# A change to a kernel

A Trainium2 kernel in raw Bass. Each change is traced through the code before it is run; then its result is given, and at the end why.

## The inputs

From the reference program:

~~~python
D_MODEL = 1024
BATCH = 1
SEQ = 512
DEPTH = 2
DEC_BATCH = 8
DEC_SEQ = 8
PAST_LEN = 4096
PAGE_SIZE = 128
D_MIX = D_MODEL
D_HALF = D_MIX // 2
LRU_HEADS = 8
LRU_HEAD_DIM = D_HALF // LRU_HEADS
LRU_CONV = 4
RG_C = 8.0
SC_CONV = 3
FFN_CONV = 3
D_FF = 2816
N_IN = 5 * D_HALF
EPS = 1e-6
kernel_name = "hybrid_rglru_shortconv_convffn_step"
_drawn_inputs = setup_inputs
def setup_inputs(seed: int = 0) -> dict:
    key = jax.random.key(seed)
    ks = iter(jax.random.split(key, 40))
    nrm = lambda shape, s: jax.random.normal(next(ks), shape, jnp.float32) * s
    d = {}
    d["x_prompt"] = nrm((BATCH, SEQ, D_MODEL), 1.0)
    d["x_sample"] = nrm((DEC_BATCH, DEC_SEQ, D_MODEL), 1.0)
    d["c_prompt"] = nrm((BATCH, D_MODEL), 1.0)
    d["c_sample"] = nrm((DEC_BATCH, D_MODEL), 1.0)
    d["state_lru_h"] = nrm((DEPTH, DEC_BATCH, D_HALF), 0.5)
    d["state_lru_conv"] = nrm((DEPTH, DEC_BATCH, LRU_CONV - 1, D_HALF), 0.5)
    d["state_sc_conv"] = nrm((DEPTH, DEC_BATCH, SC_CONV - 1, D_HALF), 0.5)
    d["state_ffn_conv"] = nrm((DEPTH, DEC_BATCH, FFN_CONV - 1, D_FF), 0.5)
    d["w_ada"] = nrm((DEPTH, D_MODEL, 6 * D_MODEL), 0.5 * D_MODEL ** -0.5)
    d["b_ada"] = nrm((DEPTH, 6 * D_MODEL), 0.01)
    d["norm1_g"] = 1.0 + nrm((DEPTH, D_MODEL), 0.01)
    d["norm2_g"] = 1.0 + nrm((DEPTH, D_MODEL), 0.01)
    d["w_in"] = nrm((DEPTH, D_MODEL, N_IN), D_MODEL ** -0.5)
    d["lru_conv_w"] = nrm((DEPTH, LRU_CONV, D_HALF), LRU_CONV ** -0.5)
    d["lru_conv_b"] = nrm((DEPTH, D_HALF), 0.01)
    d["lru_wa"] = nrm((DEPTH, LRU_HEADS, LRU_HEAD_DIM, LRU_HEAD_DIM), LRU_HEAD_DIM ** -0.5)
    d["lru_ba"] = nrm((DEPTH, D_HALF), 0.01)
    d["lru_wx"] = nrm((DEPTH, LRU_HEADS, LRU_HEAD_DIM, LRU_HEAD_DIM), LRU_HEAD_DIM ** -0.5)
    d["lru_bx"] = nrm((DEPTH, D_HALF), 0.01)
    u = jax.random.uniform(next(ks), (DEPTH, D_HALF), jnp.float32, 0.9, 0.999)
    a0 = u ** (1.0 / RG_C)
    d["lru_lambda"] = jnp.log(a0) - jnp.log1p(-a0)
    d["sc_conv_w"] = nrm((DEPTH, SC_CONV, D_HALF), SC_CONV ** -0.5)
    d["w_out"] = nrm((DEPTH, D_MIX, D_MODEL), D_MIX ** -0.5)
    d["ffn_w_up"] = nrm((DEPTH, D_MODEL, 2 * D_FF), D_MODEL ** -0.5)
    d["ffn_conv_w"] = nrm((DEPTH, FFN_CONV, D_FF), FFN_CONV ** -0.5)
    d["ffn_w_down"] = nrm((DEPTH, D_FF, D_MODEL), D_FF ** -0.5)
    d["final_g"] = 1.0 + nrm((D_MODEL,), 0.01)
    return d
def setup_inputs(seed=0):
    import zlib
    import numpy as np
    out = dict(_drawn_inputs(seed))
    spreads = {}
    factors = {'norm1_g': 3.772,
     'norm2_g': 26.719,
     'lru_ba': 43.319,
     'lru_bx': 30.467,
     'final_g': 31.062,
     'lru_conv_b': 4.554}
    for name, (base, spread) in spreads.items():
        noise = np.random.default_rng([zlib.crc32(name.encode()), seed]).standard_normal(out[name].shape)
        drawn = base * np.exp(spread * noise) if base else spread * noise
        out[name] = __import__('jax').numpy.asarray(drawn.astype(out[name].dtype))
    for name, factor in factors.items():
        out[name] = (out[name] * factor).astype(out[name].dtype)
    return out
~~~

## The kernel

This version passes the check below. Parts that the changes do not touch are left out, as marked.

~~~python
from contextlib import ExitStack
import concourse.bass as bass
from concourse import mybir
F32 = mybir.dt.float32
F32R = mybir.dt.float32r
ALU = mybir.AluOpType
ACT = mybir.ActivationFunctionType
P = 128
EPS = 1e-6
RG_C = 8.0
def hybrid_trunk_kernel(nc, a, o):
    L, D = a["w_ada"].shape[:2]
# ... lines 13 to 17 left out
    KX, KH, KF = D // P, DH // P, DFF // P
    HALF = (SEQ + NB * TS) // 2
    HP, HB = SEQ // 2, NB // 2
    HS = HALF - HP
# ... lines 22 to 30 left out
    V_FW, V_SH, V_SLC, V_SSC, V_SF, V_SP, V_NSP, VN = 108, 174, 206, 302, 366, 718, 722, 726
# ... lines 32 to 39 left out
    T_CS, T_HS, T_BS, T_GL, T_WOUT = 4, 8, 12, 16, 20
    T_UP, T_DN = [28, 48, 72], [40, 64, 88]
    TL, PL = 96, 48
    MOD_SH1, MOD_G1, MOD_SH2, MOD_SC2, MOD_G2 = 0, 16, 24, 32, 40
    MOD_SC1 = 8
    with ExitStack() as ctx:
        def sb(name, shape, dt=F32):
            return ctx.enter_context(nc.sbuf_tensor(name, shape, dt))
        def sem(name):
            return ctx.enter_context(nc.semaphore(name))
        X = sb("X", [P, KX, 2, HALF])
        NH = sb("norm_hi", [P, KX, 2, HALF], F32R)
        NL = sb("norm_lo", [P, KX, 2, HALF], F32R)
        MH = sb("mid_hi", [P, 8, 2, HALF], F32R)
        ML = sb("mid_lo", [P, 8, 2, HALF], F32R)
        RAW = sb("w_raw", [P, 2, 8, 256])
        WH = sb("w_hi", [P, 2, 8, 256], F32R)
        WL = sb("w_lo", [P, 2, 8, 256], F32R)
        AW = sb("ada_w", [P, 2048])
        CT = sb("silu_c", [P, KX, 32])
        VEC = sb("vec", [P, L, VN])
        CUR = sb("vec_now", [P, VN])
# ... lines 62 to 64 left out
        ADS = sb("ada_rows", [P, 512])
        BLK = sb("gate_w", [P, 2, KH, P])
        IDN = sb("ident", [P, P])
        ONE = sb("ones", [P, P])
        AVG = sb("avg", [P, P])
        EPST = sb("eps", [P, 1])
        STD = sb("std", [P, 6])
# ... lines 72 to 86 left out
        SQ0 = [NS[:, 0:TOK], CUR[:, 0:TOK]]
# ... lines 88 to 92 left out
        XROW = WORK[:, 0:6 * D].rearrange("p (a n) -> p a n", a=6)
# ... lines 94 to 99 left out
        PS = ctx.enter_context(nc.psum_tensor("ps", [P, 8, 512], F32))
        B_R, B_I, B_MISC, B_ADA = 4, 5, 6, 7
# ... lines 102 to 113 left out
        def slot(s):
            return PS[:, 2 * s:2 * s + 2, 0:HALF]
        def perseq(v):
            return v.rearrange("p (h b u) -> p h b u", h=2, u=1).broadcast_to([P, 2, HB, TS])
        def token_tiles():
            return [(i, i // 2, (i % 2) * P, P) if i < 4 else (i, i - 4, HP, HS) for i in range(6)]
        def half_tiles(h):
# ... lines 121 to 134 stand in the diff
        hi_half, lo_half = sem("hi_half"), sem("lo_half")
        psum_free = [sem("psum_free0"), sem("psum_free1")]
        raw_full = [sem("raw_full0"), sem("raw_full1")]
        hi_done, lo_done = sem("hi_done"), sem("lo_done")
        ada_w_full, ada_slices = sem("ada_w_full"), sem("ada_slices")
        ada_rows_ready, ada_cols_done, mod_ready = sem("ada_rows_ready"), sem("ada_cols_done"), sem("mod_ready")
        blk_full, gate_done, gate_read, xc_ready = sem("blk_full"), sem("gate_done"), sem("gate_read"), sem("xc_ready")
        lru_act, m2_ready, scan_ready = sem("lru_act"), sem("m2_ready"), sem("scan_ready")
        conv_out, gelu_out = sem("conv_out"), sem("gelu_out")
        lru_prod, prod_hi, mid_ready = sem("lru_prod"), sem("prod_hi"), sem("mid_ready")
        norm_f, norm_hi, norm_ready = sem("norm_f"), sem("norm_hi_ready"), sem("norm_ready")
        x_ready, sq_ready, acc_ready = sem("x_ready"), sem("sq_ready"), sem("acc_ready")
# ... lines 147 to 154 left out
        fg_in, y_cols, y_rows, y_out = sem("fg_in"), sem("y_cols"), sem("y_rows"), sem("y_out")
# ... lines 156 to 160 left out
        def ada_rounds(l):
            return ((l, 1), (l, 2), (l + 1, 0))[:3 if l < L - 1 else 2]
        def done(l, t):
            return l * TL + t + 5
        def read(l, t):
            return l * (TL // 2) + t // 2 + 2
# ... lines 167 to 183 left out
        def _(sp):
# ... lines 185 to 230 left out
            sp.wait_ge(lo_done, L * PL + 2)
            sp.dma_start(FGB, a["final_g"].rearrange("(u n) -> u n", u=1).broadcast_to([P, D])).then_inc(fg_in, 16)
            ys = o["y_sample"].rearrange("b t n -> (b t) n")
            for j, y in enumerate(Y_ORDER):
                i, h, t0, w = token_tiles()[y]
                sp.wait_ge(y_rows, j + 1)
# ... lines 237 to 240 left out
        def _(pool):
            pool.sem_inc(ns_stored, 1)
            nc.gpsimd.memset(IDN[:], 0.0).then_inc(pool_step, 1)
# ... lines 244 to 247 left out
            nc.gpsimd.memset(AVG[:], 1.0 / D).then_inc(ident_ready, 1)
            nc.gpsimd.memset(EPST[:], EPS).then_inc(ident_ready, 1)
# ... lines 250 to 278 left out
        def _(pe):
            T = nc.tensor
# ... lines 281 to 283 left out
            def chunk(i, s, k, xh, xl, start, stop):
                r, c = i // 2, (i % 2) * P
                for h in range(2):
# ... lines 287 to 289 left out
                    last = T.matmul(out, WL[:, r, k, c:c + P], xh[:, k, h, :], start=False, stop=stop)
                return last
            def tile(pair, i, xh, xl, order, ready=None, reads=1):
                if i % 2 == 0:
                    pe.wait_ge(lo_done, pair + (i // 2 + 3))
                pe.wait_ge(psum_free[i % 2], pair + (i // 2 + reads))
                for j, k in enumerate(order):
                    if ready is not None:
                        pe.wait_ge(ready[0], ready[1] + (j + 1))
                    last = chunk(i, i % 2, k, xh, xl, j == 0, j == len(order) - 1)
                last.then_inc(tile_done, 1)
# ... lines 301 to 305 left out
            def half_tiles_of_last_four(pair, m, after):
                for h in range(2):
                    for i in range(4):
                        if h == 0 and i % 2 == 0:
                            pe.wait_ge(lo_done, pair + (i // 2 + 3))
                        if i < 2:
                            pe.wait_ge(psum_free[i], pair + 1)
                        elif h == 0:
                            pe.wait_ge(half_free[i % 2], m * 2 - 3)
                        else:
                            pe.wait_ge(psum_free[i % 2], pair + 2)
                        for k in range(KX):
                            last = half_chunk(i, i % 2, k, h, MH, ML)
                            if k == KX - 1:
                                last.then_inc(tile_done if h else half_done, 1)
                            after(h, i, k)
            def first_quad(pair, m, after, last_bank):
                for h in range(2):
                    for tiles in ((0, 1), (2, 3)):
                        for k in range(KX):
                            if tiles[0] == 0 and k % 2 == 0:
                                pe.wait_ge(norm_ready, m * 8 - 8 + h * 4 + k // 2 + 1)
                            if h == 0 and k == 0:
                                pe.wait_ge(*((lo_half, m) if tiles[0] else (lo_done, pair + 3)))
                            if h == 0 and k == KX // 2 and tiles[0]:
                                pe.wait_ge(lo_done, pair + 4)
                            for i in tiles:
                                if k == 0 and i < 2 and h == 0 and m > 1:
                                    pe.wait_ge(half_free[i], m * 2 - 2)
                                if k == 0 and i < 2 and (h == 1 or m == 1):
                                    pe.wait_ge(psum_free[i], pair + 1)
                                if k == 0 and i == 3 and h == 1 and last_bank is not None:
                                    pe.wait_ge(*last_bank)
                                last = half_chunk(i, i, k, h, NH, NL)
                                if k == KX - 1 and h == 1:
                                    last.then_inc(tile_done, 1)
                            after(h, tiles[0], k)
            def ada_slice(n, k):
                src = EARLY[k][0] if n is None else AW
                if n is None:
                    pe.wait_ge(early_full[k], 16)
                else:
                    pe.wait_ge(ada_w_full, (n - KX) * 16 + 16)
                for g in range(4):
                    last = T.matmul(PS[32 * g:32 * g + 32, B_ADA, :], CT[:, k, :], src[:, g * 512:(g + 1) * 512],
                                    start=(k == 0), stop=(k == KX - 1))
                last.then_inc(ada_slices, 1)
            def ada_turn(m):
                pe.wait_ge(ada_rows_ready, m)
                for q in range(4):
                    last = T.transpose(PS[:, B_MISC, q * P:(q + 1) * P], ADS[:, q * P:(q + 1) * P], IDN[:])
                last.then_inc(ada_cols_done, 1)
# ... lines 358 to 364 stand in the diff
                pe.wait_ge(acc_ready, m * 2 + (h - 1))
                T.matmul(PS[:, B_R + h, 0:HALF], AVG[:], acc_of(m, h), start=True, stop=True).then_inc(stat_done, 1)
            def norm_spread(m, h):
                pe.wait_ge(diag_ready, h + 1)
                for t0, w, c in half_tiles(h):
                    last = T.matmul(PS[:, B_R + h, t0:t0 + w], ONE[0:w, :], DIAG0[0:w, c, 0:w],
                                    start=True, stop=True)
                last.then_inc(rs_done, 1)
            pe.wait_ge(ident_ready, 4)
            pe.wait_ge(c_in, 32)
            T.transpose(PS[:, B_MISC, 0:72], VROW[0:72, 14, :], IDN[0:72, 0:72]).then_inc(c_cols, 1)
            for i, h, t0, w in token_tiles():
# ... lines 377 to 379 left out
                for k in range(KX):
                    last = T.transpose(turned(i)[:, k, 0:w], XROW[0:w, i, k * P:(k + 1) * P], IDN[0:w, 0:w])
                last.then_inc(x_cols, 1)
            for h in range(2):
                norm_stats(1, h)
            pe.wait_ge(c_ready, 1)
            pe.wait_ge(std_ready, 2)
            for k in range(KX):
                ada_slice(None, k)
                if k == 2:
                    for l in range(L):
                        pe.wait_ge(v_in[l], 16 * NVEC)
                        if l == 0:
                            pe.wait_ge(x_copied, 3)
                            pe.wait_ge(x_moved, 3)
                        for i, n, b, c in VT:
# ... lines 396 to 438 stand in the diff
                            T.matmul(PS[:, b, :], BLK[:, m, c, :], XC[c][:, PADS:SB0], start=True, stop=True)
                            T.matmul(PS[:, B_MISC, m * NST_:(m + 1) * NST_], BLK[:, m, c, :],
                                     spad(XC[c])[:, :, PADS:SW], start=True, stop=True).then_inc(gate_done, 1)
                def norm_in_jobs(m, free):
                    def after(h, i, k):
                        if (h, i, k) == (1, 0, KX - 3):
                            pe.wait_ge(*free)
                            norm_mean(m, 0)
                    return after
                def norm_in_quad(m):
                    def after(h, i, k):
                        if (h, i, k) == (0, 0, KX - 2):
# ... lines 451 to 463 stand in the diff
                for g, K in enumerate(GROUPS):
# ... lines 465 to 472 stand in the diff
                                 (mid_ready, l * 30 + made) if i == 0 else None)
                            if g == 2 and i == 1:
                                pe.wait_ge(ns_ready, l + 1)
                                if l < L - 1:
                                    pe.wait_ge(mod_ready, l * 3 + 4)
                                for j, (c0, n) in enumerate(NST):
                                    last = T.transpose(PS[0:n, B_MISC if j < 4 else B_R, (j % 4) * P:(j % 4 + 1) * P],
                                                       NS[:, c0:c0 + n], IDN[:])
                                last.then_inc(ns_rows, 1)
                    made += K
                between = norm_in_jobs(l * 2 + 3, (ns_read, l * 6 + 6))
                if l < L - 1:
                    half_tiles_of_last_four(l * PL + T_DN[2] // 2 + 2, l * 2 + 3, between)
                    first_quad((l + 1) * PL, l * 2 + 3, norm_in_quad(l * 2 + 3), None)
            def after_last(h, i, k):
                if (h, i, k) == (1, 0, KX - 3):
                    pe.wait_ge(ns_read, L * 6)
                    norm_stats(L * 2 + 1, 0)
                if (h, i, k) == (1, 1, KX - 1):
                    y_tile(0)
                if (h, i, k) == (1, 2, KX // 2 - 1):
                    pe.wait_ge(std_ready, 4 * L + 1)
                    y_tile(1)
                if (h, i, k) == (1, 2, KX - 1):
# ... lines 497 to 506 stand in the diff
            vectors(act, 0, slice(0, 8))
            def split(l, n, q=0):
                s = n % 2
                act.wait_ge(raw_full[s], l * (8 * PL) + q * 16 + 16 * (n // 2 + 1))
                act.wait_ge(tile_done, l * TL + q * 4 + (2 * n + 2))
                A(WH[:, s], RAW[:, s], ACT.Copy).then_inc(hi_done, 1)
            def split_halves(l, n, part):
                s = n % 2
                if part == 0:
                    act.wait_ge(raw_full[s], l * (8 * PL) + 16 * (n // 2 + 1))
                    act.wait_ge(tile_done, l * TL + (2 * n + 2))
                    A(WH[:, s, 0:KX // 2], RAW[:, s, 0:KX // 2], ACT.Copy).then_inc(hi_half, 1)
                else:
                    A(WH[:, s, KX // 2:KX], RAW[:, s, KX // 2:KX], ACT.Copy).then_inc(hi_done, 1)
            def ada_rows(m, first=False):
                act.wait_ge(ada_slices, m * 8 + 1)
                if not first:
                    act.wait_ge(ada_cols_done, m - 1)
# ... lines 525 to 532 stand in the diff
                A(RS[h], PS[:, B_R + h, 0:HALF], ACT.Sqrt, bias=EPST[:]).then_inc(std_ready, 1)
            def square(e, i):
                act.wait_ge(x_ready, e * 12 + (i + 1))
                if i < 4:
                    A(halves(SQ[i % 2]), X[:, i], ACT.Square).then_inc(sq_ready, 1)
                else:
                    h = (i - 4) // 4
                    A(halves(SQ[i % 2])[:, h], X[:, 4 + i % 4, h], ACT.Square).then_inc(sq_ready, 1)
            def norm_round(m, sh, h, p):
# ... lines 542 to 545 left out
                    act.wait_ge(norm_ready, n - 1)
                for e in range(2):
                    k = 2 * p + e
                    ins = A(f[:, e, 0:HP], t[:, e, 0:HP], ACT.Identity, scale=GS[:, k, 0:1], bias=MOD[:, sh + k, 0:1])
                ins.then_inc(norm_p, 1)
# ... lines 551 to 557 stand in the diff
                root_mean(m, 0)
                square(e, 8)
                norm_round(m, sh, 0, 0)
                split(*split0)
                square(e, 9)
                norm_round(m, sh, 0, 1)
                norm_round(m, sh, 0, 2)
                square(e, 10)
                norm_round(m, sh, 0, 3)
# ... lines 567 to 573 stand in the diff
            act.wait_ge(c_cols, 1)
            A(SMALL[:, 0:72], PS[:, B_MISC, 0:72], ACT.Sigmoid).then_inc(c_sig, 1)
            act.preload_act_table(ACT.Sqrt)
            for i, h, t0, w in token_tiles():
                if i % 2:
                    act.wait_ge(x_cols, i + 1)
                    A(X[:, :, h, t0:t0 + w], turned(i)[:, :, 0:w], ACT.Copy).then_inc(x_copied, 1)
            act.wait_ge(x_copied, 3)
            act.wait_ge(x_moved, 3)
            for k in range(KX):
                if k >= 2:
                    act.wait_ge(dve_step, k + 2)
                A(halves(SQ0[k % 2]), X[:, k], ACT.Square).then_inc(sq_ready, 1)
            for h in range(2):
                std(1, h)
            for l in range(L):
                act.wait_ge(v_cols, l + 1)
                A(VEC[:, l, 0:366], PS[:, 4 - 4 * l, 0:366], ACT.Copy).then_inc(v_ready, 1)
                A(VEC[:, l, 366:718], PS[:, 5 - 4 * l, 0:352], ACT.Copy).then_inc(v_ready, 1)
            act.wait_ge(v_ready, 2 * L)
            for l in range(L):
                A(SMALL[:, 80 + 4 * l:84 + 4 * l], VEC[:, l, V_LAM:V_LAM + 4], ACT.Abs).then_inc(act_step, 1)
            act.wait_ge(act_step, L)
            A(SMALL[:, 88:96], SMALL[:, 80:88], ACT.Exp, scale=-1.0).then_inc(lam_e, 1)
            act.preload_act_table(ACT.Sqrt)
            split(0, 0)
            ada_rows(1, first=True)
            for part in range(2):
                split_halves(0, 1, part)
            for h in range(2):
                for p in range(4):
                    norm_round(1, MOD_SH1, h, p)
            for l in range(L):
                split(l, 2)
                for c in range(KH):
# ... lines 609 to 611 left out
                    A(pp(CIN[c % 2]), pr(slot(c)), ACT.Copy)
                    A(sp4(CIN[c % 2]), sm(slot(c)), ACT.Copy).then_inc(psum_free[c % 2], 1)
                split(l, 3)
                act.wait_ge(ns_stored, l + 1)
                for c in range(KH):
                    act.wait_ge(tile_done, done(l, T_CS + c))
                    A(pp(Z[c]), pr(slot(c % 2)), ACT.Copy)
                    A(sp4(Z[c]), sm(slot(c % 2)), ACT.Copy).then_inc(psum_free[c % 2], 1)
# ... lines 620 to 622 left out
                def gates(c):
# ... lines 624 to 626 left out
                    for m, (row, b, v) in enumerate(((TR, B_R, V_BA), (TI, B_I, V_BX))):
                        bias = CUR[:, v + c:v + c + 1]
                        A(row[:, PADS:SB0], PS[:, b, :], ACT.Sigmoid, bias=bias)
                        A(spad(row)[:, :, PADS:SW], PS[:, B_MISC, m * NST_:(m + 1) * NST_].rearrange("p (b t) -> p b t", t=TS),
                          ACT.Sigmoid, bias=bias).then_inc(gate_read, 1)
                    act.wait_ge(gate_read, l * 8 + (2 * c + 2))
                    A(TT[:, PADS:], TR[:, PADS:], ACT.Tanh, scale=CUR[:, V_SP + c:V_SP + c + 1])
                    A(TR[:, PADS:], TR[:, PADS:], ACT.Exp, scale=CUR[:, V_NSP + c:V_NSP + c + 1]).then_inc(lru_act, 1)
                def root(c):
                    act.wait_ge(m2_ready, l * 4 + (c + 1))
                    A(TT[:, PADS:], TT[:, PADS:], ACT.Sqrt).then_inc(lru_act, 1)
                def sc_round(c):
                    act.wait_ge(psum_free[c % 2], read(l, T_BS + c))
                    A(MH[:, 4 + c], halves(HID[c % 2]), ACT.Copy).then_inc(prod_hi, 1)
                gates(0)
                root(0)
                split(l, 6)
                ada_rows(l * 3 + 2)
                gates(1)
                root(1)
                split(l, 7)
                sc_round(0)
                split(l, 8)
# ... lines 650 to 653 left out
                split(l, 9)
# ... lines 655 to 657 left out
                for c in range(KH):
# ... lines 659 to 661 left out
                    A(CIN[c % 2][:, PADS:PADS + TOK].rearrange("p (h n) -> p h n", h=2), slot(c % 2),
                      ACT.Gelu_apprx_tanh).then_inc(psum_free[c % 2], 1)
                    if c == 1:
                        split(l, 10)
                    act.wait_ge(lru_prod, l * 4 + (c + 1))
                    A(MH[:, c], halves(HID[c % 2]), ACT.Copy).then_inc(prod_hi, 1)
                ada_rows(l * 3 + 3)
                split(l, 11)
                act.preload_act_table(ACT.Sqrt)
                for m in range(4):
# ... lines 672 to 681 stand in the diff
                        split(l, T_UP[g] // 2 + 1, q)
                    for e in range(2):
                        act.wait_ge(tile_done, l * TL + q * 4 + (T_UP[g] + e + 5))
                        A(pp(CIN[e]), pr(slot(e)), ACT.Copy)
                        A(sp4(CIN[e]), sm(slot(e)), ACT.Copy).then_inc(psum_free[e], 1)
                    split(l, T_UP[g] // 2 + 2, q)
                    for e in range(2):
                        act.wait_ge(conv_out, l * KF + q * 2 + (made + e + 1))
                        A(GE[e][:, PADS:], UC[e][:, PADS:], ACT.Gelu_apprx_tanh).then_inc(gelu_out, 1)
                    for e in range(2):
                        act.wait_ge(psum_free[e], l * PL + q * 2 + (T_UP[g] // 2 + 3))
                        A(MH[:, bass.ds(q * 2 + e, 1)].rearrange("p o h n -> p (o h) n"), halves(HID[e]), ACT.Copy)\
                            .then_inc(prod_hi, 1)
                made = 0
                for g, K in enumerate(GROUPS):
# ... lines 697 to 699 left out
                        up_quad(0, 0, 0, 2)
                    with act.Fori(1 if g == 0 else 0, K // 2) as q:
                        up_quad(g, q, made, 0)
                    nd = T_DN[g] // 2
                    split(l, nd + 1)
# ... lines 705 to 710 stand in the diff
                            square(l * 2 + 1, m)
                            if m % 2:
                                split(l, nd + 2 + m // 2)
                        act.wait_ge(ns_rows, l + 1)
                        for i, (c0, n) in enumerate(NST):
# ... lines 716 to 722 stand in the diff
            std(L * 2 + 1, 0)
            for i in range(8, 12):
                square(L * 2 - 1, i)
            std(L * 2 + 1, 1)
        @block.vector
        def _(dve):
# ... lines 729 to 737 left out
            dve.sem_inc(psum_free[0], 1)
            dve.sem_inc(psum_free[1], 1)
            def split(l, n, q=0):
                s = n % 2
                dve.wait_ge(hi_done, l * PL + q * 2 + (n + 1))
                V.tensor_tensor(WL[:, s], RAW[:, s], WH[:, s].bitcast(F32), ALU.subtract).then_inc(lo_done, 1)
            def split_half(m, l, n, part):
                s, k = n % 2, slice(0, KX // 2) if part == 0 else slice(KX // 2, KX)
                dve.wait_ge(*((hi_done, l * PL + (n + 1)) if part else (hi_half, m)))
# ... lines 747 to 753 left out
            def modulation(m, c0, bias):
                dve.wait_ge(ada_cols_done, m)
                out = MOD[:, c0:c0 + 16, :].rearrange("p (g q) j -> p g q j", g=4)
                src = PS[:, B_MISC, :].rearrange("p (q g j) -> p g q j", q=4, g=4)[:, :, :, 0:NJ]
                b = bias.rearrange("p (g q u) -> p g q u", g=4, u=1).broadcast_to([P, 4, 4, NJ])
                V.tensor_tensor(out, src, b, ALU.add).then_inc(mod_ready, 1)
            def gains(c0, v):
                step(V.tensor_scalar(GS[:], MOD[:, c0:c0 + KX, :], 1.0, None, ALU.add))
                g = CUR[:, v:v + KX].rearrange("p (k u) -> p k u", u=1).broadcast_to([P, KX, NJ])
# ... lines 763 to 767 left out
            def sum_square(e, i):
                dve.wait_ge(sq_ready, KX + e * 12 + (i + 1))
                if i < 4:
                    step(V.tensor_copy(ACC, SQ[0]) if i == 0 else V.tensor_tensor(ACC, ACC, SQ[i % 2], ALU.add))
                else:
                    h = (i - 4) // 4
                    acc = halves(ACC)[:, h]
                    ins = V.tensor_tensor(acc, acc, halves(SQ[i % 2])[:, h], ALU.add)
                    if i % 4 == 3:
                        ins.then_inc(acc_ready, 1)
                    else:
                        step(ins)
# ... lines 780 to 793 left out
            def normalise(m, sh, h, fill):
                n = m * 8 - 8 + h * 4
                rs = (PS[:, B_R + h, 0:HALF] if m == 1 else RS[h]).rearrange("p (u n) -> p u n", u=1).broadcast_to([P, 2, HALF])
                def scaled(p):
                    V.tensor_tensor(halves(T1[p % 2]), k_pair(X, p, h), rs, ALU.mult).then_inc(t1_ready, 1)
# ... lines 799 to 802 left out
                for p in range(5):
                    if p < 4:
                        f, t = sm(halves(HID[p % 2])), sm(halves(T1[p % 2]))
                        step(V.tensor_tensor(f, t, seqs(GS, p, h), ALU.mult))
                        V.tensor_tensor(f, f, seqs(MOD[:, sh:sh + KX], p, h), ALU.add).then_inc(norm_f, 1)
# ... lines 808 to 813 left out
            def residual(wait, s, xm, mod, free, signal=None):
# ... lines 815 to 818 left out
                V.tensor_tensor(tmp, sm(slot(s)), perseq(mod(1, NJ)), ALU.mult).then_inc(psum_free[s], 1)
                dve.wait_ge(psum_free[s], free)
# ... lines 821 to 825 left out
            def half_residual(l, e, t, c, i):
# ... lines 827 to 840 left out
                else:
                    ins.then_inc(psum_free[s], 1)
                    dve.wait_ge(psum_free[s], read(l, t + mm))
                xs = x[:, HP:HALF].rearrange("p (b t) -> p b t", t=TS)
                V.tensor_tensor(xs, xs, tmp, ALU.add).then_inc(x_ready, 1)
# ... lines 846 to 855 left out
            def end_and_norm(l, e, t, c, split0, split1, sh):
                m = e + 2
                end_of_first_half(l, e, t, c)
                def fill(p):
                    if p == 0:
                        half_residual(l, e, t, c, 9)
                    if p == 1:
                        split(*split0)
                    if p == 2:
                        sum_square(e, 8)
                        sum_square(e, 9)
                        half_residual(l, e, t, c, 10)
                    if p == 3:
                        half_residual(l, e, t, c, 11)
                        sum_square(e, 10)
                normalise(m, sh, 0, fill)
                sum_square(e, 11)
                split_half(m, *split1, 0)
                split_half(m, *split1, 1)
                inverse_root(m, 1)
                normalise(m, sh, 1, lambda p: None)
# ... lines 877 to 890 left out
            for i, h, t0, w in token_tiles():
                if i % 2 == 0:
                    dve.wait_ge(x_cols, i + 1)
                    V.tensor_copy(X[:, :, h, t0:t0 + w], turned(i)[:, :, 0:w]).then_inc(x_moved, 1)
# ... lines 895 to 934 left out
            for l in range(L):
# ... lines 936 to 939 left out
                for c in range(KH):
                    row, s = CIN[c % 2], c % 2
                    step(V.tensor_copy(spad(row)[:, :, 0:3], slc[:, :, :, c]))
                    dve.wait_ge(psum_free[s], read(l, c))
# ... lines 944 to 960 left out
                split(l, 4)
                split(l, 5)
                def c_times_h(c):
                    s = c % 2
                    dve.wait_ge(psum_free[s], read(l, T_CS + c))
                    dve.wait_ge(tile_done, done(l, T_HS + c))
                    V.tensor_tensor(pp(Z[c]), pp(Z[c]), pr(slot(s)), ALU.mult)
                    V.tensor_tensor(sp4(Z[c]), sp4(Z[c]), sm(slot(s)), ALU.mult).then_inc(psum_free[s], 1)
                    dve.wait_ge(psum_free[s], read(l, T_HS + c))
# ... lines 970 to 978 left out
                def lru_scan(c):
# ... lines 980 to 982 left out
                    h0 = CUR[:, V_SH:V_SH + 32].rearrange("p (b c) -> p b c", c=KH)
# ... lines 984 to 991 left out
                def sc_product(c):
                    s = c % 2
                    step(conv3(CIN[0], Z[c], lambda k: CUR[:, V_SW + 4 * k + c:V_SW + 4 * k + c + 1]))
                    dve.wait_ge(tile_done, done(l, T_BS + c))
                    product(HID[s], pp(CIN[0]), sp4(CIN[0]), slot(s), psum_free[s])
                def sc_low(c):
                    dve.wait_ge(prod_hi, l * 30 + (c + 1))
                    low(ML[:, 4 + c], halves(HID[c % 2]), MH[:, 4 + c], mid_ready)
                c_times_h(0)
                c_times_h(1)
                lru_m2(0)
                c_times_h(2)
                lru_scan(0)
                split(l, 6)
# ... lines 1006 to 1016 stand in the diff
                sc_product(2)
                lru_scan(2)
                sc_low(2)
                sc_product(3)
                split(l, 9)
# ... lines 1022 to 1024 left out
                for c in range(KH):
                    s = c % 2
                    dve.wait_ge(psum_free[s], read(l, T_GL + c))
                    gl = CIN[s][:, PADS:PADS + TOK].rearrange("p (h n) -> p h n", h=2)
                    product(HID[s], pp(XC[c]), sp4(XC[c]), gl, lru_prod)
                    if c == 1:
                        split(l, 10)
                    dve.wait_ge(prod_hi, l * 30 + (c + 5))
                    low(ML[:, c], halves(HID[s]), MH[:, c], mid_ready)
                split(l, 11)
# ... lines 1035 to 1048 stand in the diff
                ssf = CUR[:, V_SF:V_SF + 352].rearrange("p (b k m) -> p b k m", k=2, m=KF)
                nfs = NS[:, N_FS:N_FS + 352].rearrange("p (b k m) -> p b k m", k=2, m=KF)
                nfp = NS[:, N_FP:N_FP + 44].rearrange("p (k m) -> p k m", m=KF)
                def up_quad(g, q, made, v_slot):
                    if v_slot == 0:
                        split(l, T_UP[g] // 2 + 1, q)
                    for e in range(2):
                        row = CIN[e]
                        ch = bass.ds(q * 2 + (made + e), 1)
                        step(V.tensor_copy(spad(row)[:, :, 1:3], ssf[:, :, :, ch].rearrange("p b k o -> p b (k o)")))
                        dve.wait_ge(psum_free[e], l * PL + q * 2 + (T_UP[g] // 2 + 2))
                        V.tensor_copy(nfp[:, :, ch].rearrange("p k o -> p (k o)"), row[:, SB0 - 2:SB0])
                        V.tensor_copy(nfs[:, :, :, ch].rearrange("p b k o -> p b (k o)"), spad(row)[:, :, SW - 2:SW])
                        conv3(UC[e], row, lambda k: CUR[:, bass.ds(q * 2 + (V_FW + KF * k + made + e), 1)])\
                            .then_inc(conv_out, 1)
                        if e == (0 if v_slot else 1):
                            split(l, T_UP[g] // 2 + 2, q)
                    for e in range(2):
                        dve.wait_ge(tile_done, l * TL + q * 4 + (T_UP[g] + 2 + e + 5))
                        dve.wait_ge(gelu_out, l * KF + q * 2 + (made + e + 1))
                        product(HID[e], pp(GE[e]), sp4(GE[e]), slot(v_slot + e), psum_free[e])
                        dve.wait_ge(prod_hi, l * 30 + q * 2 + (8 + made + e + 1))
                        mid = bass.ds(q * 2 + e, 1)
                        low(ML[:, mid].rearrange("p o h n -> p (o h) n"), halves(HID[e]),
                            MH[:, mid].rearrange("p o h n -> p (o h) n"), mid_ready)
                made = 0
                for g, K in enumerate(GROUPS):
                    base, at, first = step.base, step.n, 0
                    if g == 0:
                        up_quad(0, 0, 0, 2)
                        first = 1
                        assert step.n == at + UP_STEPS
                    with dve.Fori(first, K // 2) as q:
                        step.base, step.n = base + at + q * UP_STEPS, 0
# ... lines 1083 to 1089 stand in the diff
                        base, at = step.base, step.n
                        with dve.Fori(0, 2) as q:
                            step.base, step.n = base + at + q * 4, 0
                            for e in range(4):
                                if e % 2 == 0:
                                    split(l, nd + 1 + e // 2, q)
                                residual(l * TL + q * 4 + (T_DN[g] + e + 5), e % 2,
                                         X[:, bass.ds(q * 4 + e, 1)].rearrange("p o h n -> p (o h) n"),
                                         lambda a_, b_, e=e: MOD[:, bass.ds(q * 4 + (MOD_G2 + e), 1), a_:b_]
                                         .rearrange("p o j -> p (o j)"),
                                         l * PL + q * 2 + (T_DN[g] // 2 + e // 2 + 2))
                            assert step.n == 4
                        step.base, step.n = base, at + 8
                    else:
                        V.tensor_copy(XTMP[:, 0, 0:1], NS[:, 0:1]).then_inc(ns_ready, 1)
                        dve.wait_ge(ns_ready, l + 1)
                        split(l, nd + 1)
                        if l < L - 1:
                            step(V.tensor_copy(CUR[:], VEC[:, l + 1, :]))
                            dve.wait_ge(mod_ready, l * 3 + 4)
                            gains(MOD_SC1, V_N1)
                        for m in range(4):
                            residual(done(l, T_DN[g] + m), m % 2, X[:, m], lambda a_, b_, m=m: MOD[:, MOD_G2 + m, a_:b_],
                                     read(l, T_DN[g] + m), x_ready)
                            if m:
                                sum_square(l * 2 + 1, m - 1)
                            if m % 2:
                                split(l, nd + 2 + m // 2)
                        if l < L - 1:
                            end_and_norm(l, l * 2 + 1, T_DN[g], MOD_G2, (l, PL), (l + 1, 1), MOD_SH1)
                    made += K
            def y_row(j):
                i, h, t0, w = token_tiles()[Y_ORDER[j]]
                dve.wait_ge(y_cols, j + 1)
                V.scalar_tensor_tensor(out=YROW[i][0:w].rearrange("p (b n) -> p b n", b=2),
                                       in0=PS[0:w, Y_BANK[j]:Y_BANK[j] + 2, :],
                                       scalar=RST[0:w, 3 * h + t0 // P:3 * h + t0 // P + 1],
                                       in1=FGB[0:w].rearrange("p (b n) -> p b n", b=2),
                                       op0=ALU.mult, op1=ALU.mult).then_inc(y_rows, 1)
            end = (L - 1, L * 2 - 1, T_DN[2], MOD_G2)
            end_of_first_half(*end)
            dve.wait_ge(fg_in, 16)
            sum_square(L * 2 - 1, 8)
            half_residual(*end, 9)
            y_row(0)
            sum_square(L * 2 - 1, 9)
# ... lines 1136 to 1160 left out
    L, DB, _, DH = inputs["state_lru_conv"].shape
# ... lines 1162 to 1170 left out
~~~

## The check

Each version is built for the chip and then run in the instruction-level simulator with its race detector on. The run must end, and the outputs must be finite and agree with the reference within bounds. A version can fail by a data race, a semaphore race, a deadlock, NaN or inf, wrong values, a read of memory that it has not written, or a refusal by the build. The simulator fills memory that was never written with NaN and refuses most reads of bytes that still belong to an earlier tile. The race detector takes semaphore waits and drains, with what follows from them, as order. Queue order serves between TensorE's matmuls and transposes, except in the row-tile case below; on another engine it does not order a compute instruction's write after an earlier compute instruction's read, whatever the distance. It also counts as data races, when nothing orders them, two engines on one PSUM bank and 32-partition quadrant, reads included; two matmuls from different row tiles of one tiling mode into one bank and quadrant; and two Pool instructions in which different Q7 cores both read or both write the same 16 partitions, the cores being counted from each operand's start partition. A wait on an engine's compute instruction covers its earlier compute instructions. Most reads of SBUF or PSUM bytes last written under another tensor's name are refused, padding included.

## Change 1, to the kernel above

~~~diff
--- before.py
+++ after.py
@@ -121,14 +121,14 @@
             return [(t0, w, 3 * h + t0 // P) for _, hh, t0, w in token_tiles() if hh == h]
         def turned(i):
             return PS[:, 2 * (i % 3):2 * (i % 3) + 2, :].rearrange("p b (q n) -> p (b q) n", n=P)
-        def stat_bank(h):
-            return PS[:, B_R + h, 400:406]
+        def stat_bank(m, h):
+            return PS[:, 2 if m == 2 * L + 1 and h else B_R + h, 400:406]
         def acc_of(m, h):
             return halves(ACC0 if m == 1 else ACC)[:, h]
         def k_pair(t, p, h):
             return t[:, 2 * p:2 * p + 2, h, :]
         Y_ORDER = [0, 1, 4, 2, 3, 5]
-        Y_BANK = [6, 4, 6, 0, 2, 6]
+        Y_BANK = [6, 4, 6, 0, 4, 6]
         tile_done = sem("tile_done")
         half_done, norm_p = sem("half_done"), sem("norm_p")
         half_free = [sem("half_free0"), sem("half_free1")]
@@ -358,7 +358,7 @@
             def norm_stats(m, h):
                 pe.wait_ge(acc_ready, m * 2 + (h - 1))
                 for t0, w, c in half_tiles(h):
-                    last = T.matmul(stat_bank(h)[0:w, c:c + 1], acc_of(m, h)[:, t0:t0 + w], AVG[:, 0:1],
+                    last = T.matmul(stat_bank(m, h)[0:w, c:c + 1], acc_of(m, h)[:, t0:t0 + w], AVG[:, 0:1],
                                     start=True, stop=True)
                 last.then_inc(stat_done, 1)
             def norm_mean(m, h):
@@ -396,43 +396,43 @@
                             last = T.transpose(PS[:, b - 4 * l, c:c + n], VROW[0:n, 7 * l + i, :], IDN[0:n, 0:n])
                         last.then_inc(v_cols, 1)
             ada_turn(1)
+            def y_part(j, ks):
+                i, h, t0, w = token_tiles()[Y_ORDER[j]]
+                for k in ks:
+                    last = T.transpose(PS[0:w, Y_BANK[j] + k // 4, (k % 4) * P:(k % 4 + 1) * P], X[:, k, h, t0:t0 + w], IDN[:])
+                return last
             def y_tile(j):
-                i, h, t0, w = token_tiles()[Y_ORDER[j]]
-                for k in range(KX):
-                    last = T.transpose(PS[0:w, Y_BANK[j] + k // 4, (k % 4) * P:(k % 4 + 1) * P], X[:, k, h, t0:t0 + w], IDN[:])
-                last.then_inc(y_cols, 1)
+                y_part(j, range(KX)).then_inc(y_cols, 1)
             pe.wait_ge(mod_ready, 1)
             for h in range(2):
                 norm_spread(1, h)
             first_quad(0, 1, lambda h, i, k: None, None)
             for l in range(L):
-                rounds = len(ada_rounds(l))
-                def slice_after(t):
-                    i, k = (t - 4) // 8, (t - 4) % 8
-                    if t == 4:
+                def slice_after(n):
+                    if n == 0:
                         pe.wait_ge(psum_free[1], l * PL + 3)
-                    if i < rounds:
-                        if k == 0:
-                            pe.wait_ge(ada_rows_ready, l * 3 + (i + 1))
-                        ada_slice(l * 24 + (8 + 8 * i + k), k)
+                    if n % 8 == 0:
+                        pe.wait_ge(ada_rows_ready, l * 3 + (n // 8 + 1))
+                    ada_slice(l * 24 + 8 + n, n % 8)
                 for t in range(4, T_WOUT + 4):
                     if t < T_WOUT:
                         tile(l * PL + t // 4 * 2, t % 4, NH, NL, range(KX), reads=0 if t < 6 else 1)
                     else:
                         tile(l * PL + t // 4 * 2, t % 4, MH, ML, [4, 5, 6, 7, 0, 1, 2, 3],
                              (mid_ready, l * 30) if t == T_WOUT else None)
-                    if t in (12, 20):
-                        if t == 12:
-                            pe.wait_ge(gate_read, l * 8 + 4)
-                        ada_turn(l * 3 + (2 if t == 12 else 3))
-                    slice_after(t)
+                    if t in (14, 21):
+                        if t == 14:
+                            pe.wait_ge(gate_read, l * 8 + 6)
+                        ada_turn(l * 3 + (2 if t == 14 else 3))
+                    if t != 6 and t < 21:
+                        slice_after(t - (4 if t < 6 else 5))
                     if t in (9, 11, 13, 15):
                         c = (t - 9) // 2
                         pe.wait_ge(xc_ready, l * 4 + (c + 1))
                         if c == 0:
                             pe.wait_ge(blk_full, l * 64 + 64)
                         else:
-                            if c == 2:
+                            if c == 3:
                                 pe.wait_ge(mod_ready, l * 3 + 2)
                             pe.wait_ge(gate_read, l * 8 + 2 * c)
                         for m, b in ((0, B_R), (1, B_I)):
@@ -451,13 +451,9 @@
                             norm_mean(m, 1)
                     return after
                 between = norm_in_jobs(l * 2 + 2, (gate_read, l * 8 + 8))
-                def after_w_out(h, i, k):
-                    between(h, i, k)
-                    if i % 2 == 1 and k == KX - 1:
-                        slice_after(T_WOUT + 4 + 2 * h + i // 2)
-                half_tiles_of_last_four(l * PL + T_WOUT // 2 + 2, l * 2 + 2, after_w_out)
+                half_tiles_of_last_four(l * PL + T_WOUT // 2 + 2, l * 2 + 2, between)
                 pe.wait_ge(mod_ready, l * 3 + 3)
-                first_quad(l * PL + T_UP[0] // 2, l * 2 + 2, norm_in_quad(l * 2 + 2), (ada_rows_ready, l * 3 + rounds + 1))
+                first_quad(l * PL + T_UP[0] // 2, l * 2 + 2, norm_in_quad(l * 2 + 2), (ada_rows_ready, l * 3 + 3))
                 for i in range(4):
                     tile(l * PL + 2 + T_UP[0] // 2, i, NH, NL, range(KX), reads=0 if i < 2 else 1)
                 made = 8
@@ -465,8 +461,15 @@
                     with pe.Fori(2 if g == 0 else 0, K // 2) as q:
                         for i in range(4):
                             tile(l * PL + q * 2 + T_UP[g] // 2, i, NH, NL, range(KX))
+                    if g == 1 and l < L - 1:
+                        ada_turn(l * 3 + 4)
                     if g == 0 and l < L - 1:
-                        ada_turn(l * 3 + 4)
+                        for i in range(8):
+                            tile(l * PL + i // 4 * 2 + T_DN[g] // 2, i % 4, MH, ML, range(K),
+                                 (mid_ready, l * 30 + made) if i == 0 else None)
+                            slice_after(16 + i)
+                        made += K
+                        continue
                     with pe.Fori(0, 2 if g < 2 else 1) as q:
                         for i in range(4):
                             tile(l * PL + q * 2 + T_DN[g] // 2, i, MH, ML, range(K),
@@ -497,10 +500,16 @@
                     pe.wait_ge(y_rows, 1)
                     y_tile(2)
             half_tiles_of_last_four((L - 1) * PL + T_DN[2] // 2 + 2, L * 2 + 1, after_last)
+            pe.wait_ge(psum_free[0], read(L - 1, T_DN[2] + KX - 2))
+            pe.wait_ge(x_ready, L * 24 - 1)
+            y_part(3, range(KX - 1))
+            pe.wait_ge(y_rows, 2)
+            y_part(4, range(KX - 1))
+            norm_stats(L * 2 + 1, 1)
+            for j in (3, 4):
+                y_part(j, [KX - 1]).then_inc(y_cols, 1)
             pe.wait_ge(y_rows, 3)
-            norm_stats(L * 2 + 1, 1)
-            for j in (3, 4, 5):
-                y_tile(j)
+            y_tile(5)
         @block.scalar
         def _(act):
             A = nc.scalar.activation
@@ -525,8 +534,8 @@
                 A(ADS[:], PS[:, B_ADA, :], ACT.Copy).then_inc(ada_rows_ready, 1)
             def std(m, h):
                 act.wait_ge(stat_done, m * 2 + (h - 1))
-                A(STD[:, 3 * h:3 * h + 2], stat_bank(h)[:, 3 * h:3 * h + 2], ACT.Sqrt, bias=EPST[:])
-                A(STD[0:HS, 3 * h + 2:3 * h + 3], stat_bank(h)[0:HS, 3 * h + 2:3 * h + 3], ACT.Sqrt,
+                A(STD[:, 3 * h:3 * h + 2], stat_bank(m, h)[:, 3 * h:3 * h + 2], ACT.Sqrt, bias=EPST[:])
+                A(STD[0:HS, 3 * h + 2:3 * h + 3], stat_bank(m, h)[0:HS, 3 * h + 2:3 * h + 3], ACT.Sqrt,
                   bias=EPST[0:HS, :]).then_inc(std_ready, 1)
             def root_mean(m, h):
                 act.wait_ge(stat_done, m * 2 + (h - 1))
@@ -551,7 +560,7 @@
                 act.wait_ge(norm_p, n + 1)
                 act.wait_ge(norm_f, n + 1)
                 A(k_pair(NH, p, h), f, ACT.Copy).then_inc(norm_hi, 1)
-            def end_and_norm(l, e, split0, split1, sh, between):
+            def end_and_norm(l, e, split0, split1, sh):
                 m = e + 2
                 for i in range(4, 8):
                     square(e, i)
@@ -567,7 +576,6 @@
                 square(e, 11)
                 split_halves(*split1, part=0)
                 split_halves(*split1, part=1)
-                between()
                 root_mean(m, 1)
                 for p in range(4):
                     norm_round(m, sh, 1, p)
@@ -672,10 +680,7 @@
                     square(l * 2, m)
                     if m % 2:
                         split(l, 12 + m // 2)
-                def end_of_sqrt():
-                    if l < L - 1:
-                        ada_rows(l * 3 + 4)
-                end_and_norm(l, l * 2, (l, T_UP[0] // 2), (l, T_UP[0] // 2 + 1), MOD_SH2, end_of_sqrt)
+                end_and_norm(l, l * 2, (l, T_UP[0] // 2), (l, T_UP[0] // 2 + 1), MOD_SH2)
                 act.preload_act_table(ACT.Gelu_apprx_tanh)
                 def up_quad(g, q, made, v_slot):
                     if v_slot == 0:
@@ -705,6 +710,8 @@
                     if g < 2:
                         for n in range(nd + 2, nd + 5):
                             split(l, n)
+                        if g == 0 and l < L - 1:
+                            ada_rows(l * 3 + 4)
                     else:
                         act.preload_act_table(ACT.Sqrt)
                         for m in range(4):
@@ -716,7 +723,7 @@
                             A(NSR[0:n, i, :], PS[0:n, B_MISC if i < 4 else B_R, (i % 4) * P:(i % 4 + 1) * P],
                               ACT.Copy).then_inc(ns_read, 1)
                         if l < L - 1:
-                            end_and_norm(l, l * 2 + 1, (l, PL), (l + 1, 1), MOD_SH1, lambda: None)
+                            end_and_norm(l, l * 2 + 1, (l, PL), (l + 1, 1), MOD_SH1)
                     made += K
             for i in range(4, 8):
                 square(L * 2 - 1, i)
@@ -1006,11 +1013,11 @@
                 c_times_h(3)
                 lru_m2(1)
                 lru_scan(1)
-                modulation(l * 3 + 2, 16, CUR[:, 16:32])
                 split(l, 7)
                 sc_product(0)
                 sc_low(0)
                 sc_product(1)
+                modulation(l * 3 + 2, 16, CUR[:, 16:32])
                 split(l, 8)
                 lru_m2(2)
                 sc_low(1)
@@ -1035,14 +1042,14 @@
                 for m in range(4):
                     residual(done(l, T_WOUT + m), m % 2, X[:, m], lambda a_, b_, m=m: MOD[:, MOD_G1 + m, a_:b_],
                              read(l, T_WOUT + m), x_ready)
-                    if m == 0:
+                    if m:
+                        sum_square(l * 2, m - 1)
+                    if m % 2:
+                        split(l, 12 + m // 2)
+                    if m == 1:
                         modulation(l * 3 + 3, 32, CUR[:, 32:48])
                         dve.wait_ge(mod_ready, l * 3 + 3)
                         gains(MOD_SC2, V_N2)
-                    else:
-                        sum_square(l * 2, m - 1)
-                    if m % 2:
-                        split(l, 12 + m // 2)
                 if l < L - 1:
                     step(V.tensor_copy(BNEXT[:], VEC[:, l + 1, 0:16]))
                 end_and_norm(l, l * 2, T_WOUT, MOD_G1, (l, T_UP[0] // 2), (l, T_UP[0] // 2 + 1), MOD_SH2)
@@ -1083,7 +1090,7 @@
                         up_quad(g, q, made, 0)
                         assert step.n == UP_STEPS, step.n
                     step.base, step.n = base, at + UP_STEPS * (K // 2)
-                    if g == 0 and l < L - 1:
+                    if g == 1 and l < L - 1:
                         modulation(l * 3 + 4, MOD_SH1, BNEXT[:])
                     nd = T_DN[g] // 2
                     if g < 2:
~~~

### Trace

1. The hunks in order.
- `stat_bank(m, h)` puts the final h=1 statistics in bank 2, and `Y_BANK[4]` goes from 2 to 4.
- `norm_stats` passes `m`.
- `y_part` splits `y_tile` by k.
- `slice_after` counts n (ada matmuls into bank 7, `B_ADA`).
- The turns (bank 6) move to t=14 and t=21.
- The gate wait on `mod_ready` moves to c=3.
- The last four ada slices leave the w_out halves, and `last_bank` becomes `l*3+3`.
- Round l*3+4 runs during the group-0 down tiles, and its turn follows the group-1 up tiles.
- The tail on PE is reordered.
- ACT: `std` arguments change, and `ada_rows(l*3+4)` moves.
- DVE: three `modulation` calls move.

2. Slice counts. t=4,5 give n=0,1, t=6 gives none, and t=7..20 give n=2..15. That is 16 slices per layer. Layer 0 adds `slice_after(16 + i)` for i=0..7, so it reaches n=23. The old code made 24 for layer 0 and 16 for layer 1, so the totals agree. The `ada_w_full` targets still rise by 16 per slice: l=0 uses n=8..31, l=1 starts at 32.

3. `ada_rows(2)` waits for `ada_slices` 17. The passing code's 9 for round 1 after eight early slices implies a base of one, so 17 means n=7, issued after tile 12. Can tile 12 be reached first? It needs `lo_done` 9, which is split 6. ACT does split 6 before `ada_rows`, and DVE does it before `c_times_h(3)`. Slice n=8 at t=13 waits for `ada_rows_ready` 2, so bank 7 is copied before the new start. Closed.

4. Turn 2 at t=14 writes bank 6 after `gate_read` 6. The c=2 gates wrote bank 6 at t=13 and ACT has read them by then. The c=3 gates at t=15 wait for `mod_ready` 2, so the modulation read is over too. The c=2 gates no longer need that wait, because no turn precedes them.

5. Does this cycle? DVE now waits for turn 2 after `sc_product(1)`. PE tile 14 needs split 7 and the read of t=12 by `sc_product(0)`; both precede. `gate_read` 6 needs ACT `gates(2)`, in unprinted lines after `split(l, 8)`. That split needs `tile_done` 18, which is t=13. Could `gates(2)` sit behind `sc_round(2)`? DVE runs `lru_m2(2)` before `sc_product(2)`, and the former needs ACT's results for c=2, so the passing order already has `gates(2)` first. `sc_round(1)` needs only `sc_product(1)`, before the modulation. No cycle.

6. Round 3: n=15 follows tile 20. Tile 20 needs split 10 and mid values 1..8, all of which ACT serves before `ada_rows(l*3+3)`. ACT then waits for slice 15, and PE reaches it without split 11. Tile 21 needs no new split. Turn 3 waits for that copy, whose ACT position is after `gates(3)`, so bank 6 is free. DVE takes residual m=1 (tile 21), split 12, then the modulation. ACT's split 12 needs `tile_done` 26, which is tile 21, and its squares 0 and 1 need only residuals 0 and 1. `gains` and `mod_ready` 3 still come before the normalisation, and residuals read MOD 16..23 while this writes 32..47.

7. The FFN `first_quad` covers banks 6 and 7 with slot 3. Bank 6 is protected by `mod_ready` l*3+3. Bank 7 by `ada_rows_ready` l*3+3, as no accumulation is now open there: n=15 was the stop of its round. The passing code had to wait for one more round in layer 0; that round now comes later.

8. Group 0 has tiles 28..39, so K=6; down tiles are 40..47. The unrolled pairs are `i // 4 * 2 + 20`, with i%4 from 0 to 3, equal to the loop's q*2. Only i=0 waits on mid values, l*30+8+1..6. Those follow DVE's product on slots 2 and 3, so writing bank 7 at n=16 is safe. `made += K` precedes `continue`, so the next group starts at 14.

9. ACT copies round 4 after splits 21..24. Split 24 needs `tile_done` 50, tile 45, and tiles 46 and 47 use split 23. PE can finish n=23. Target 33 is base 1 plus 32 slices. The turn comes after the group-1 up tiles, and DVE's modulation matches it at g=1. `ADS` is rewritten only after `ada_cols_done` 3. The group-2 `NS` transposes wait for `mod_ready` l*3+4 before touching bank 6. `BNEXT` stays written before, and MOD 0..15 is read next only after that same count. Closed.

10. Loader of `AW`: its lines are unprinted. If those loads share an in-order queue with weight loads that tiles 28..39 need, delaying n=16 to tile 40 could stall. The printed lines do not show such an interleaving.

11. Tail, L=2. PE waits for `psum_free[0]` read(1,94) = 97, the h=1 residual of k=6, and `x_ready` 47 of 48. So X rows k=0..6 of h=1 are written. `y_part(3)` uses banks 0 and 1, both read by DVE; the remaining residual k=7 reads slot 1 h=1, bank 3. Different bank, different X row.

12. `y_part(4)` goes to banks 4 and 5 after `y_rows` 2, which is y_row(1) with those banks. Could DVE withhold y_rows 2 until the second statistics? The passing PE waited for `y_rows` 3 before those, so no. Statistics go to bank 2 after `acc_ready` 10, behind all DVE reads of slot 1. ACT reads bank 2 while PE writes bank 1 and bank 5. The k=7 pieces follow that same wait, so X k=7 is finished. `y_cols` reaches 4 and then 5 in j order, then j=5 uses bank 6 after `y_rows` 3. While DVE reads 0 and 1 for j=3, PE writes 5, 6 or 7.

13. The Trainium skill's PSUM page ("PSUM — Partial Sum Buffer") names bank by quadrant as the collision unit. The columns 400..405 of bank 2 are written for 128 partitions, or HS=32 in the last column, exactly what `std` reads. An fp32 transpose with its start flag clears bits only, so the k=7 piece leaves earlier columns' data intact.

14. Everything printed closes. The riskiest new access is the early `y_part(3)` into banks 0 and 1, closed by `pe.wait_ge(psum_free[0], read(L - 1, T_DN[2] + KX - 2))` and the `x_ready` wait. The remaining doubt is the unprinted loader queue. The forecast is a pass.

Verdict before the run: it passes the check (chance of passing: 79 in 100).

### Result

The version passed the check. It also gave the right result on a Trainium2 chip.

## Why change 1 passed

A near version deadlocked:

~~~text
DeadlockException: Deadlock detected!
simulate(): machine quiescent with 11 timeline(s) still parked — deadlock:
  Core 0: PE waits for DVE, DVE waits for PE.
  The program has branches, so an instruction said to be still to come may never run.
  Core 0: PE is stuck at I-1430 (EventSemaphore, just before kernel.py:288): lo_done (Sem112) is 9 and must be >= 10. DVE I-9206 (TensorTensor, kernel.py:750) would add 1, but comes 1 instruction after I-9204, where DVE is stuck; 52 more instructions would add to it.
[cut]
~~~

From that version to this one:

~~~diff
--- before.py
+++ after.py
@@ -1014,9 +1014,9 @@
                 lru_m2(1)
                 lru_scan(1)
-                modulation(l * 3 + 2, 16, CUR[:, 16:32])
                 split(l, 7)
                 sc_product(0)
                 sc_low(0)
                 sc_product(1)
+                modulation(l * 3 + 2, 16, CUR[:, 16:32])
                 split(l, 8)
                 lru_m2(2)
~~~

The place that could most easily have broken is the PE/DVE handshake around the second ada turn. `ada_turn(l * 3 + 2)` is issued after tile 14. For l=0 that tile waits for `lo_done` 6 + 1 + 3 = 10, which DVE's `split(l, 7)` supplies, and for `psum_free[0]` 8, which `sc_product(0)` supplies. DVE's `modulation(l * 3 + 2, ...)` waits for `ada_cols_done` 2, which that turn supplies. Here DVE runs `split(l, 7)`, `sc_product(0)` and `sc_product(1)` first, so tile 14 and the turn can proceed.

In the near version the modulation came before `split(l, 7)`. The message shows PE stuck with `lo_done` 9 and needing 10, and the DVE instruction I-9206 that would add 1 coming after I-9204, where DVE is stuck. The cut part hides DVE's wait, likely `dve.wait_ge(ada_cols_done, m)` with m=2.

The deciding rule comes from the code: an engine must not wait for a turn before issuing what the tile ahead of that turn needs. The other side holds too: tile 15's c=3 gates wait for `mod_ready` 2, and the modulation precedes `split(l, 8)`, which is first needed at tile 16.

The trace in hindsight. Step 5 decided it: "PE tile 14 needs split 7 and the read of t=12 by `sc_product(0)`; both precede." These are the two dependencies that the moved modulation must follow, and the near version broke both.

Step 13 is false in "The columns 400..405 of bank 2 are written". For h=1, c is 3, 4 and 5, so columns 403..405 are written, and `std` reads those three.

Step 5 (`gates(2)` in left-out lines), step 6 (place of `gates(3)`), step 10 (the `AW` loader) and step 12 (DVE's order near `y_rows`, taken from the earlier kernel) rested on unprinted lines. The simulator pass and the right chip result settle that these caused no hang in those runs.

To carry over. When a PE step that another engine waits for is moved behind a later tile, list every split and PSUM read which that tile needs, and check that the waiting engine issues its own among them before its wait and that the others do not depend on that wait.
